# A change to a kernel

A Trainium2 kernel in Tile. Each change is traced through the code before it is run; then its result is given, and at the end why.

## The inputs

From the reference program:

~~~python
D_MODEL = 1024
BATCH = 1
SEQ = 256
DEPTH = 2
MLSTM_HEADS = 4
MLSTM_QK_DIM = 64
MLSTM_V_DIM = 128
MLSTM_CONV = 4
MLSTM_CHUNK = 64
DSA_HEADS = 8
DSA_HEAD_DIM = 64
DSA_LATENT = 128
IDX_HEADS = 8
IDX_DIM = 32
IDX_TOPK_MAX = 256
QUERY_BLOCK = 128
REL_BUCKETS = 32
REL_MAX_DIST = 128
D_FF = 2816
N_EXPERTS = 8
TOP_K = 2
D_FF_EXPERT = 3584
MOE_BLOCK = 256
N_DENSE = (DEPTH + 1) // 2
N_MOE = DEPTH // 2
DN_ALPHA = (2 * DEPTH) ** 0.25
DN_BETA = (8 * DEPTH) ** -0.25
LN_EPS = 1e-5
A_QK = 2 * MLSTM_HEADS * MLSTM_QK_DIM
A_V = MLSTM_HEADS * MLSTM_V_DIM
A_GATE = 2 * MLSTM_HEADS
B_Q = DSA_HEADS * DSA_HEAD_DIM
I_Q = IDX_HEADS * IDX_DIM
PROJ_SIZES = (A_QK, A_V, A_V, A_GATE, B_Q, DSA_LATENT, I_Q, IDX_DIM, IDX_HEADS, D_MODEL, D_MODEL)
D_IN_PROJ = sum(PROJ_SIZES)
kernel_name = 'hybrid_mlstm_dsa_moe_deepnorm'
_drawn_inputs = setup_inputs
def setup_inputs(seed: int = 0) -> dict:
    key = jax.random.key(seed)
    ks = jax.random.split(key, 24)
    nrm = lambda k, shape, sc: jax.random.normal(k, shape, jnp.float32) * sc
    D = D_MODEL
    gate_bias = jnp.stack([nrm(ks[3], (DEPTH, MLSTM_HEADS), 0.1),
                           3.0 + nrm(ks[4], (DEPTH, MLSTM_HEADS), 0.5)], axis=1)
    return {
        'x': nrm(ks[0], (BATCH, SEQ, D), 1.0),
        'w_in': nrm(ks[1], (DEPTH, D, D_IN_PROJ), D ** -0.5),
        'mlstm_conv_w': nrm(ks[2], (DEPTH, MLSTM_CONV, A_QK), MLSTM_CONV ** -0.5),
        'mlstm_gate_bias': gate_bias,
        'mlstm_norm_g': 1.0 + nrm(ks[5], (DEPTH, A_V), 0.02),
        'dsa_kv_norm_g': 1.0 + nrm(ks[6], (DEPTH, DSA_LATENT), 0.02),
        'dsa_w_uk': nrm(ks[7], (DEPTH, DSA_HEADS, DSA_HEAD_DIM, DSA_LATENT), DSA_HEAD_DIM ** -0.5),
        'dsa_w_uv': nrm(ks[8], (DEPTH, DSA_HEADS, DSA_LATENT, DSA_HEAD_DIM), DSA_LATENT ** -0.5),
        'rel_bias': nrm(ks[9], (REL_BUCKETS, DSA_HEADS), 0.5),
        'w_branch_a': nrm(ks[10], (DEPTH, A_V, D), A_V ** -0.5 * DN_BETA),
        'w_branch_b': nrm(ks[11], (DEPTH, B_Q, D), B_Q ** -0.5 * DN_BETA),
        'w_out': nrm(ks[12], (DEPTH, D, D), D ** -0.5 * DN_BETA),
        'ln_g': 1.0 + nrm(ks[13], (DEPTH, 2, D), 0.02),
        'ln_b': nrm(ks[14], (DEPTH, 2, D), 0.02),
        'dense_w_gate': nrm(ks[15], (N_DENSE, D, D_FF), D ** -0.5),
        'dense_w_up': nrm(ks[16], (N_DENSE, D, D_FF), D ** -0.5),
        'dense_w_down': nrm(ks[17], (N_DENSE, D_FF, D), D_FF ** -0.5 * DN_BETA),
        'router_w': nrm(ks[18], (N_MOE, D, N_EXPERTS), D ** -0.5),
        'expert_w_gate': nrm(ks[19], (N_MOE, N_EXPERTS, D, D_FF_EXPERT), D ** -0.5),
        'expert_w_up': nrm(ks[20], (N_MOE, N_EXPERTS, D, D_FF_EXPERT), D ** -0.5),
        'expert_w_down': nrm(ks[21], (N_MOE, N_EXPERTS, D_FF_EXPERT, D), D_FF_EXPERT ** -0.5 * DN_BETA),
    }
def setup_inputs(seed=0):
    import zlib
    import numpy as np
    out = dict(_drawn_inputs(seed))
    spreads = {}
    factors = {'mlstm_norm_g': 8.0, 'dsa_kv_norm_g': 8.0, 'rel_bias': 2.688}
    for name, (base, spread) in spreads.items():
        noise = np.random.default_rng([zlib.crc32(name.encode()), seed]).standard_normal(out[name].shape)
        drawn = base * np.exp(spread * noise) if base else spread * noise
        out[name] = __import__('jax').numpy.asarray(drawn.astype(out[name].dtype))
    for name, factor in factors.items():
        out[name] = (out[name] * factor).astype(out[name].dtype)
    return out
~~~

## The kernel

This version passes the check below. Parts that the changes do not touch are left out, as marked.

~~~python
import math
from contextlib import ExitStack
import numpy as np
import concourse.bacc as bacc
import concourse.bass as bass
import concourse.tile as _tile
from concourse import mybir
from concourse.bass_utils import run_bass_kernel_spmd as _run
from concourse.masks import make_identity
from concourse._compat import with_exitstack
F32 = mybir.dt.float32
F32R = mybir.dt.float32r
# ... lines 13 to 15 left out
OP = mybir.AluOpType
# ... lines 17 to 19 left out
D = 1024
S = 256
DEPTH = 2
KT = D // 128
TT = S // 128
NH_A = 4
DV = 128
NH_B = 8
NI = 8
TOPK = min(256, S // 4)
BUCKETS = 32
MAX_DIST = 128
FF = 2816
FFE = 3584
NE = 8
CH = 512
ALPHA = (2 * DEPTH) ** 0.25
EPS = 1e-5
NEG = -1e30
GONE = -3.0e38
O_QK, O_V, O_O, O_IF, O_BQ, O_BC, O_IQ, O_IK, O_IW, O_GA, O_GB, O_END = (
    0, 512, 1024, 1536, 1544, 2056, 2184, 2440, 2472, 2480, 3504, 4528)
U_SP, U_IQ, U_BQ, U_QK, U_V, U_O, U_GA, U_GB, U_BA, U_BB, U_OUT, U_N = (
    0, 1, 2, 4, 6, 8, 10, 14, 18, 20, 22, 26)
@with_exitstack
def tile_hybrid_decoder(
# ... lines 46 to 65 left out
    out: bass.AP,
):
    nc = tc.nc
    mm = nc.tensor.matmul
    cpool = ctx.enter_context(tc.tile_pool(name="cpool", bufs=1))
    wpool = ctx.enter_context(tc.tile_pool(name="wpool", bufs=1))
    xpool = ctx.enter_context(tc.tile_pool(name="xpool", bufs=1))
    psA = ctx.enter_context(tc.tile_pool(name="psA", bufs=4, space=PSUM))
    psB = ctx.enter_context(tc.tile_pool(name="psB", bufs=4, space=PSUM))
    dpool = ctx.enter_context(tc.tile_pool(name="dpool", bufs=1, space=DRAM))
    def bankA(name, dt=F32):
# ... lines 77 to 91 stand in the diff
                lo = pool.tile([128, 1024], F32R, tag="lo", name=f"{name}_l{i}", bufs=bufs)
                nc.vector.tensor_sub(lo, r, hi.bitcast(F32))
                self.h.append(hi)
                self.l.append(lo)
        def hi(self, o, n):
# ... lines 97 to 113 stand in the diff
    nc.vector.tensor_copy(identr, ident)
    ones = cpool.tile([128, 128], F32, name="ones")
    nc.vector.memset(ones, 1.0)
    onesc = cpool.tile([128, 128], F32, name="onesc")
    nc.vector.memset(onesc, 1.0 / 128.0)
    tri = cpool.tile([128, 128], F32, name="tri")
    nc.gpsimd.affine_select(tri, ones, pattern=[[1, 128]], compare_op=OP.is_gt, fill=0.0,
                            base=0, channel_multiplier=-1)
    cmask = cpool.tile([128, S], F32, name="cmask")
    nc.vector.memset(cmask, 0.0)
    nc.gpsimd.affine_select(cmask[:, 128:], cmask[:, 128:], pattern=[[-1, 128]], compare_op=OP.is_ge,
                            fill=NEG, base=0, channel_multiplier=1)
    nhalf = cpool.tile([128, S], F32, name="nhalf")
    nc.vector.memset(nhalf, -0.5)
    sel = cpool.tile([4, 4, 128], F32, name="sel")
    for h in range(4):
        nc.vector.tensor_copy(sel[:, h, :], ident[0:4, h:h + 1].to_broadcast([4, 128]))
    ones4 = cpool.tile([4, S], F32, name="ones4")
    nc.vector.memset(ones4, 1.0)
    iota128 = cpool.tile([128, 2, 128], F32, name="iota128")
    for b in range(2):
# ... lines 135 to 167 stand in the diff
        b = 2 if n < 64 else 1
        ve = pool.tile([128, n], F32, tag=f"{tag}e", name=f"{tag}e", bufs=b)
        nc.vector.tensor_scalar(ve, var, EPS, None, op0=OP.add)
        rs = pool.tile([128, n], F32, tag=f"{tag}r", name=f"{tag}r", bufs=b)
        nc.gpsimd.tensor_tensor(rs, ve, nhalf[:, :n], op=OP.pow)
        return rs
    def load_ln(l, i, alloc):
        gb = []
        for n, src in (("g", lng), ("b", lnb)):
            t_ = alloc(f"ln{n}{l}{i}")
# ... lines 178 to 193 stand in the diff
            ps = bankB(f"{name}{g}")
            for j in range(4):
# ... lines 196 to 229 stand in the diff
        nc.gpsimd.dma_start(cw, convw[l])
        kg = pool.tile([128, 1], F32, name="kg")
        nc.gpsimd.dma_start(kg, kvg[l])
        ukt = pool.tile([128, 512], F32, name="ukt")
        nc.gpsimd.dma_start(ukt, wuk[l])
        uvt = pool.tile([128, 512], F32, name="uvt")
# ... lines 236 to 242 stand in the diff
        for r in range(4):
            if r % 2:
                nc.vector.tensor_copy(ik[32 * r:32 * r + 32], psp[96:128, 0:S])
            else:
                nc.scalar.copy(ik[32 * r:32 * r + 32], psp[96:128, 0:S])
        iwT = pool.tile([NI, S], F32, tag="s1", name="iwT", bufs=10)
        nc.vector.tensor_scalar(iwT, psp[0:NI, 0:S], 1.0 / 16.0, None, op0=OP.mult)
        irow = pool.tile([4, S], F32, tag="s1", name="irow", bufs=10)
        nc.vector.tensor_scalar(irow, psp[32:36, 0:S], gbs[:, 0:1], None, op0=OP.add)
        frow = pool.tile([4, S], F32, tag="s1", name="frow", bufs=10)
        nc.vector.tensor_scalar(frow, psp[64:68, 0:S], gbs[:, 1:2], None, op0=OP.add)
# ... lines 254 to 264 left out
        for tt in range(TT):
# ... lines 266 to 269 left out
        for tt in range(TT):
            n = 128 * (tt + 1)
            cm = cmask[:, S - n:]
            acc = pool.tile([128, n], F32, tag=f"acc{tt}", name=f"acc{tt}", bufs=1)
            nc.vector.tensor_copy(acc, cm)
            pss = [bankB(f"psc{tt}{r}") for r in range(4)]
# ... lines 276 to 279 left out
            for r in range(4):
                rl = pool.tile([128, 2, S], F32, tag="relu", name=f"relu{tt}{r}", bufs=2)
                nc.scalar.activation(rl[:, :, 0:n], pss[r][:, 0:2 * n].rearrange("p (g s) -> p g s", g=2), AF.Relu)
                for g in range(2):
                    h = 4 * g + r
                    nc.vector.scalar_tensor_tensor(acc, rl[:, g, 0:n], iw[:, tt, h:h + 1], acc,
                                                   op0=OP.mult, op1=OP.add)
            m8 = pool.tile([128, 8], F32, tag="m8", name="m8", bufs=2)
            for _ in range(TOPK // 8):
                nc.vector.max(m8, acc)
                nc.vector.match_replace(acc, m8, acc, -3.4e38)
            nc.vector.tensor_scalar(acc, acc, GONE, NEG, op0=OP.is_gt, op1=OP.mult)
# ... lines 292 to 297 stand in the diff
        for tt in range(TT):
            mm(pms[:, tt:tt + 1], sq[:, tt * 128:(tt + 1) * 128], onesc[:, 0:1], start=True, stop=True)
        rs = rsqrt(pool, pms[:, 0:TT], TT, "kv")
        dg = pool.tile([128, S], F32, tag="s1", name="dg", bufs=10)
        for tt in range(TT):
            nc.vector.tensor_scalar(dg[:, tt * 128:(tt + 1) * 128], ident, rs[:, tt:tt + 1], None, op0=OP.mult)
        prs = bankB("prs")
        mm(prs[:, 0:S], ones, dg, start=True, stop=True)
        ckv = pool.tile([128, S], F32, tag="s1", name="ckv", bufs=10)
        nc.vector.scalar_tensor_tensor(ckv, bcs, kg, prs[:, 0:S], op0=OP.mult, op1=OP.mult)
        KTt = k4("KTt").rearrange("p (j s) -> p j s", j=4)
# ... lines 309 to 315 left out
        for tt in range(TT):
# ... lines 317 to 328 left out
        for tt in range(TT):
# ... lines 330 to 335 left out
            for g in range(2):
# ... lines 337 to 356 left out
                pT = k4(f"pT{tt}{g}")[:, 0:4 * n].rearrange("p (a h q) -> p a h q", h=4, q=128)
# ... lines 358 to 379 left out
        nc.scalar.activation(ab, ab, AF.Exp, scale=-1.0)
# ... lines 381 to 391 left out
        nc.scalar.activation(em, em, AF.Exp, scale=-1.0)
        pcol = bankB("pcol")
        for tt in range(TT):
# ... lines 395 to 401 left out
        for g in range(2):
# ... lines 403 to 405 left out
            for j in range(2):
                h = 2 * g + j
                nc.scalar.activation(DT0[:, h], ps[:, j * S:(j + 1) * S], AF.Exp, bias=cols[:, 0, 0, h:h + 1],
                                     scale=-1.0)
                nc.scalar.activation(DT1[:, h], ps[:, j * S + 128:(j + 1) * S], AF.Exp,
                                     bias=cols[:, 1, 0, h:h + 1], scale=-1.0)
        for blk in (DT0[:, :, 0:128], DT1):
            nc.gpsimd.affine_select(blk, blk, pattern=[[0, 4], [1, 128]], compare_op=OP.is_ge, fill=0.0,
                                    base=0, channel_multiplier=-1)
        qk = k4("qk").rearrange("p (j t) -> p j t", j=4)
        for g in range(2):
# ... lines 417 to 420 left out
            for j in range(2):
# ... lines 422 to 424 left out
                nc.scalar.copy(ub[:, 3:], ps[:, j * S:(j + 1) * S])
                cv = pool.tile([128, S], F32, tag="cv", name=f"cv{jj}", bufs=2)
                nc.vector.tensor_scalar(cv, ub[:, 0:S], cw[:, jj, 0:1], None, op0=OP.mult)
                for tap in range(1, 4):
                    nc.vector.scalar_tensor_tensor(cv, ub[:, tap:tap + S], cw[:, jj, tap:tap + 1], cv,
                                                   op0=OP.mult, op1=OP.add)
# ... lines 431 to 443 stand in the diff
        for h in range(4):
            q = slice(64 * (h % 2), 64 * (h % 2) + 64)
            ps = bankB(f"pst{h}")
            mm(ps[:, 0:S], qk[q, 2 + h // 2, 0:128], qk[q, h // 2, :], start=True, stop=True,
               tile_position=(64 * (h % 2), 0))
            mm(ps[:, S:S + 128], qk[q, 2 + h // 2, 128:256], qk[q, h // 2, 128:256], start=True, stop=True,
               tile_position=(64 * (h % 2), 0))
            P = pool.tile([128, S + 128], F32, tag="PTm", name=f"PTm{h}", bufs=4)
            nc.vector.scalar_tensor_tensor(P[:, 0:S], ps[:, 0:S], 1.0 / 32.0, DT0[:, h], op0=OP.mult, op1=OP.mult)
            nc.vector.scalar_tensor_tensor(P[:, S:], ps[:, S:S + 128], 1.0 / 32.0, DT1[:, h],
                                           op0=OP.mult, op1=OP.mult)
            PTs.append(P)
        ag = []
        us = [wu(U_O, "o0"), wu(U_O + 1, "o1")]
        pss = [bankA("po0"), bankA("po1")]
        proj(pss, us)
        for tt in range(TT):
# ... lines 461 to 464 left out
        for tt in range(TT):
            ya = pool.tile([128, 512], F32, tag="yab", name=f"ya{tt}", bufs=2)
            den = pool.tile([128, 4], F32, tag="den", name=f"den{tt}", bufs=2)
            mv = pool.tile([128, 4, 2], F32, tag="mv", name=f"mv{tt}", bufs=2)
            pn = []
            for g in range(2):
# ... lines 471 to 479 left out
                st = pool.tile([128, 2, 6], F32, tag="gst", name="gst", bufs=2)
# ... lines 481 to 500 left out
        for w, base in (("a", U_GA), ("b", U_GB)):
            for c in range(2):
                us = [wu(base + 2 * c, f"g{w}{c}0"), wu(base + 2 * c + 1, f"g{w}{c}1")]
                pss = [bankA(f"pg{w}{c}{tt}") for tt in range(TT)]
# ... lines 505 to 509 left out
        mg = [k4(f"mg{tt}") for tt in range(TT)]
        for c in range(2):
            for w, base, yT in (("a", U_BA, yaT), ("b", U_BB, ybT)):
                u = wu(base + c, f"br{w}{c}")
                for tt in range(TT):
                    ps = bankA(f"pb{w}{c}{tt}")
                    sl = slice(tt * 128, (tt + 1) * 128)
                    for k in range(4):
                        wh, wl = u.hi(k * 512, 512), u.lo(k * 512, 512)
                        mm(ps, yT[0][:, k, sl], wh, start=(k == 0), stop=False)
                        mm(ps, yT[0][:, k, sl], wl, start=False, stop=False)
                        mm(ps, yT[1][:, k, sl], wh, start=False, stop=(k == 3))
                    t_ = tg[w, c][:, tt]
                    m = mg[tt][:, c * 512:(c + 1) * 512]
                    if w == "a":
                        nc.vector.scalar_tensor_tensor(m, t_, 1.0, ps, op0=OP.add, op1=OP.mult)
# ... lines 526 to 638 stand in the diff
                    k = 4 * g + j
                    nc.tensor.transpose(ps[:, j * 128:(j + 1) * 128], xres[tt][:, k * 128:(k + 1) * 128], ident)
                nc.scalar.copy(xf[:, 4 * g:4 * g + 4, 0:128], ps.rearrange("p (j t) -> p j t", j=4))
            pr = bankB(f"pr{tt}")
            for k in range(KT):
                mm(pr[:, 0:NE], xf[:, k, 0:128], rw[:, k], start=(k == 0), stop=(k == KT - 1))
            nc.vector.tensor_copy(lg[:, tt], pr[:, 0:NE])
        for tt in range(TT):
            nc.scalar.copy(xg[tt][0], xres[tt])
            nc.vector.tensor_sub(xg[tt][1], xres[tt], xg[tt][0].bitcast(F32))
        m8 = pool.tile([128, TT, 8], F32, name="m8")
        ix = pool.tile([128, TT, 8], U32, name="ix")
        for tt in range(TT):
# ... lines 652 to 680 left out
        Ge = pool.tile(shp, F32, name="Ge")
        nc.vector.tensor_tensor(ms[0], ms[0], g0.to_broadcast(shp), op=OP.mult)
        nc.vector.tensor_tensor(Ge, ms[1], ex.to_broadcast(shp), op=OP.mult)
# ... lines 684 to 691 left out
        acc = xres
        for tt in range(TT):
            nc.vector.tensor_scalar(acc[tt], xres[tt], ALPHA, None, op0=OP.mult)
        def gather(es, blk, sfx):
            n = 128 * len(es)
            oh = pool.tile([128, TT, 256], F32R, tag="oh", name=f"oh{sfx}", bufs=2)
            for i, e in enumerate(es):
                for tt in range(TT):
                    nc.vector.tensor_scalar(oh[:, tt, i * 128:(i + 1) * 128], iota128[:, blk],
                                            rank[:, tt, e:e + 1], None, op0=OP.is_equal)
            xe = [(pool.tile([128, KT, 128], F32R, tag="xeh", name=f"xeh{sfx}{i}", bufs=3),
                   pool.tile([128, KT, 128], F32R, tag="xel", name=f"xel{sfx}{i}", bufs=3))
                  for i in range(len(es))]
            for g in range(KT // 2):
                for s in range(2):
                    ps = bankA(f"pga{sfx}{g}{s}")
                    for j in range(2):
                        k = 2 * g + j
                        for tt in range(TT):
                            mm(ps[:, j * n:(j + 1) * n], xg[tt][s][:, k * 128:(k + 1) * 128],
                               oh[:, tt, 0:n], start=(tt == 0), stop=(tt == TT - 1))
                    p4 = ps[:, 0:2 * n].rearrange("p (j i t) -> p j i t", j=2, t=128)
                    for i in range(len(es)):
                        dst = xe[i][s][:, 2 * g:2 * g + 2]
                        if s == 0:
                            nc.scalar.copy(dst, p4[:, :, i])
# ... lines 718 to 785 stand in the diff
def _cols(w, width):
    k, n = w.shape
    return [_k256(w[:, i:i + width]) for i in range(0, n, width)]
def _half(w):
    out = []
    for i in range(0, w.shape[1], 512):
        for a in range(0, w.shape[0], 512):
            out.append(_k256(w[a:a + 512, i:i + 512]))
    return out
def _pack(x, w_in, mlstm_conv_w, mlstm_gate_bias, mlstm_norm_g, dsa_kv_norm_g, dsa_w_uk, dsa_w_uv, rel_bias,
# ... lines 796 to 798 left out
    for l in range(DEPTH):
        w = w_in[l]
        sp = np.zeros((D, 128), w.dtype)
# ... lines 802 to 805 left out
        us = [_k256(np.concatenate([sp, w[:, O_BC:O_IQ]], axis=1))]
        us += _cols(w[:, O_IQ:O_IK], 256)
        us += _cols(w[:, O_BQ:O_BC], 256)
        us += _cols(w[:, O_QK:O_V], 256)
        us += _half(w[:, O_V:O_O])
        us += _half(w[:, O_O:O_IF])
        us += _half(w[:, O_GA:O_GB])
        us += _half(w[:, O_GB:O_END])
        us += _half(w_branch_a[l])
        us += _half(w_branch_b[l])
# ... lines 816 to 827 stand in the diff
            w.reshape(NE, 2, 4, 128, FFE // CH, CH).transpose(0, 4, 1, 3, 2, 5)).reshape(NE, FFE // CH, 2, 128, 2048))
    ex.append(np.ascontiguousarray(
        expert_w_down[0].reshape(NE, FFE // CH, 2, 2, 128, D).transpose(0, 1, 2, 4, 3, 5)
    ).reshape(NE, FFE // CH, 2, 128, 2048))
    dist = np.maximum(255 - np.arange(512), 0)
    exact = BUCKETS // 2
    ratio = np.log(np.maximum(dist, 1).astype(np.float32) / np.float32(exact)) / np.float32(
        math.log(MAX_DIST / exact))
    large = np.minimum(exact + (ratio * np.float32(BUCKETS - exact)).astype(np.int32), BUCKETS - 1)
# ... lines 837 to 839 left out
    return dict(
        x=c(x[0]),
        xt=c(_k256(x[0].T)),
        wmix=np.stack(mix),
# ... lines 844 to 849 left out
        relb=c(rel_bias),
        bucket1h=onehot,
        lng=c(ln_g),
        lnb=c(ln_b),
        wdense=np.stack(dn),
        router=c(router_w[0].reshape(KT, 128, NE).transpose(1, 0, 2)),
        egate=ex[0],
        eup=ex[1],
        edown=ex[2],
# ... lines 859 to 869 left out
~~~

## The check

Each version is built for the chip and then run in the instruction-level simulator with its race detector on. The run must end, and the outputs must be finite and agree with the reference within bounds. A version can fail by a data race, a semaphore race, a deadlock, NaN or inf, wrong values, a read of memory that it has not written, or a refusal by the build. The simulator fills memory that was never written with NaN and refuses most reads of bytes that still belong to an earlier tile. Tile gives a tile its slot at its first write; tiles of one tag take their slots in the order in which the code first writes them, while other ready work may be reordered; a deadlock over slots is found when the kernel is built.

## Change 1, to the kernel above

~~~diff
--- before.py
+++ after.py
@@ -77,15 +77,28 @@
         return psA.tile([128, 512], dt, tag="A", name=name)
     def bankB(name, dt=F32):
         return psB.tile([128, 512], dt, tag="B", name=name)
-    def load(src, name, pool=None, bufs=4):
-        raw = (pool or wpool).tile([128, 2048], F32, tag="raw", name=f"{name}_r", bufs=bufs)
-        nc.sync.dma_start(raw, src)
+    NRAW, NHL = 4, 4
+    ring = {"pool": None, "raw": 0, "hl": 0, "iraw": 0, "ihl": 0}
+    def extend(pool, raw, hl):
+        ring.update(pool=pool, raw=raw, hl=hl, iraw=0, ihl=0)
+    def pick(kind, shared):
+        n = ring[kind] + shared
+        i = ring["i" + kind] % n
+        ring["i" + kind] += 1
+        return (ring["pool"], ring[kind]) if i < ring[kind] else (wpool, shared)
+    def load(src, name, parts=1):
+        pool, bufs = pick("raw", NRAW)
+        raw = pool.tile([128, 2048], F32, tag="raw", name=f"{name}_r", bufs=bufs)
+        n = 2048 // parts
+        for p in range(parts):
+            nc.sync.dma_start(raw[:, p * n:(p + 1) * n], src[:, p * n:(p + 1) * n])
         return raw
     class Unit:
-        def __init__(self, raw, name, pool=None, bufs=4):
-            pool = pool or wpool
+        def __init__(self, src, name, parts=1):
+            raw = load(src, name, parts)
             self.h, self.l = [], []
             for i in range(2):
+                pool, bufs = pick("hl", NHL)
                 r = raw[:, i * 1024:(i + 1) * 1024]
                 hi = pool.tile([128, 1024], F32R, tag="hi", name=f"{name}_h{i}", bufs=bufs)
                 nc.scalar.copy(hi, r)
@@ -97,17 +110,14 @@
             return self.h[o // 1024][:, o % 1024:o % 1024 + n]
         def lo(self, o, n):
             return self.l[o // 1024][:, o % 1024:o % 1024 + n]
-    def unit(src, name):
-        return Unit(load(src, name), name)
     def mm3(ps, lh, ll, rh, rl, start, stop):
         mm(ps, lh, rh, start=start, stop=False)
         mm(ps, lh, rl, start=False, stop=False)
         mm(ps, ll, rh, start=False, stop=stop)
-    def new_x(name):
-        return [xpool.tile([128, D], F32, tag="xres", name=f"{name}{tt}", bufs=3) for tt in range(TT)]
-    xres = new_x("x0")
-    xraw = wpool.tile([128, 2048], F32, tag="raw", name="xt_r", bufs=4)
-    nc.sync.dma_start(xraw, xt)
+    xraw = wpool.tile([128, 2048], F32, tag="raw", name="xt_r", bufs=NRAW)
+    for p in range(2):
+        nc.sync.dma_start(xraw[:, p * 1024:(p + 1) * 1024], xt[:, p * 1024:(p + 1) * 1024])
+    xres = [xpool.tile([128, D], F32, name=f"xres{tt}") for tt in range(TT)]
     ident = cpool.tile([128, 128], F32, name="ident")
     make_identity(nc, ident)
     identr = cpool.tile([128, 128], F32R, name="identr")
@@ -135,33 +145,37 @@
         nc.gpsimd.iota(iota128[:, b], pattern=[[1, 128]], base=128 * b, channel_multiplier=0,
                        allow_small_or_imprecise_dtypes=True)
     bias_d = dpool.tile([NH_B, 512], F32, name="bias_d")
-    t1 = cpool.tile([128, NH_B, S], F32, name="t1")
+    t1 = cpool.tile([128, NH_B, S], F32, tag="t1", name="t1")
     relt = cpool.tile([BUCKETS, NH_B], F32, name="relt")
-    b1h = xpool.tile([BUCKETS, 512], F32, tag="xres", name="b1h", bufs=3)
-    nc.gpsimd.dma_start(relt, relb)
-    nc.gpsimd.dma_start(b1h, bucket1h)
-    pbias = bankB("pbias")
-    mm(pbias[:NH_B, :], relt, b1h, start=True, stop=True)
-    brow = xpool.tile([NH_B, 512], F32, tag="xres", name="brow", bufs=3)
-    nc.vector.tensor_copy(brow, pbias[:NH_B, :])
-    nc.gpsimd.dma_start(bias_d, brow)
-    flip = xpool.tile([128, 128], F32, tag="xres", name="flip", bufs=3)
-    nc.gpsimd.affine_select(flip, ones, pattern=[[1, 128]], compare_op=OP.is_equal, fill=0.0,
-                            base=-127, channel_multiplier=1)
-    for g in range(4):
-        t1r = xpool.tile([128, 2, S], F32, tag="xres", name=f"t1r{g}", bufs=3)
-        nc.gpsimd.dma_start(t1r, bass.AP(tensor=bias_d.tensor, offset=bias_d.offset + 1024 * g,
-                                         ap=[[1, 128], [512, 2], [1, S]]))
-        ps = bankB(f"pt1{g}")
-        mm(ps, flip, t1r.rearrange("p h s -> p (h s)"), start=True, stop=True)
-        nc.scalar.copy(t1[:, 2 * g:2 * g + 2].rearrange("p h s -> p (h s)"), ps)
+    def build_bias(k4):
+        b1h = k4("b1h")[:BUCKETS, 0:512]
+        nc.gpsimd.dma_start(relt, relb)
+        nc.gpsimd.dma_start(b1h, bucket1h)
+        flip = k4("flip")[:, 0:128]
+        nc.gpsimd.affine_select(flip, ones, pattern=[[1, 128]], compare_op=OP.is_equal, fill=0.0,
+                                base=-127, channel_multiplier=1)
+        pbias = bankB("pbias")
+        mm(pbias[:NH_B, :], relt, b1h, start=True, stop=True)
+        brow = k4("brow")[:NH_B, 0:512]
+        nc.vector.tensor_copy(brow, pbias[:NH_B, :])
+        nc.gpsimd.dma_start(bias_d, brow)
+        for g in range(2):
+            t1r = k4(f"t1r{g}").rearrange("p (h s) -> p h s", h=4)
+            nc.gpsimd.dma_start(t1r, bass.AP(tensor=bias_d.tensor, offset=bias_d.offset + 2048 * g,
+                                             ap=[[1, 128], [512, 4], [1, S]]))
+            for j in range(2):
+                ps = bankB(f"pt1{g}{j}")
+                mm(ps, flip, t1r[:, 2 * j:2 * j + 2].rearrange("p h s -> p (h s)"), start=True, stop=True)
+                h = 4 * g + 2 * j
+                nc.scalar.copy(t1[:, h:h + 2].rearrange("p h s -> p (h s)"), ps)
     def new_xT():
         return (xpool.tile([128, KT, S], F32R, tag="xTh", name="xTh"),
                 xpool.tile([128, KT, S], F32R, tag="xTl", name="xTl"))
     xT = new_xT()
-    nc.scalar.copy(xT[0].rearrange("p k t -> p (k t)"), xraw)
-    nc.vector.tensor_sub(xT[1].rearrange("p k t -> p (k t)"), xraw,
-                         xT[0].bitcast(F32).rearrange("p k t -> p (k t)"))
+    for p in range(2):
+        xi = xraw[:, p * 1024:(p + 1) * 1024].rearrange("p (k t) -> p k t", t=S)
+        nc.scalar.copy(xT[0][:, 4 * p:4 * p + 4], xi)
+        nc.vector.tensor_sub(xT[1][:, 4 * p:4 * p + 4], xi, xT[0][:, 4 * p:4 * p + 4].bitcast(F32))
     for tt in range(TT):
         nc.gpsimd.dma_start(xres[tt], x[tt * 128:(tt + 1) * 128])
     def rsqrt(pool, var, n, tag):
@@ -178,16 +192,25 @@
             nc.gpsimd.dma_start(t_, src[l, i].partition_broadcast(128))
             gb.append(t_)
         return gb
-    def layer_norm(pool, y, gb, dst):
+    def add_stats(pool, tt, srcs):
         st = pool.tile([128, 2, 6], F32, tag="lnst", name="lnst", bufs=2)
-        for c in range(2):
-            nc.vector.bn_stats(st[:, c], y[:, c * 512:(c + 1) * 512])
+        for c, ps in srcs:
+            xc = xres[tt][:, c * 512:(c + 1) * 512]
+            if ps is not None:
+                nc.vector.scalar_tensor_tensor(xc, xc, ALPHA, ps, op0=OP.mult, op1=OP.add)
+            nc.vector.bn_stats(st[:, c], xc)
+        return st
+    def layer_norm(pool, tt, st, gb):
         mv = pool.tile([128, 2], F32, tag="lnmv", name="lnmv", bufs=2)
         nc.vector.bn_aggr(mv, st)
         rs = rsqrt(pool, mv[:, 1:2], 1, "ln")
-        nc.vector.tensor_scalar(dst, y, mv[:, 0:1], rs, op0=OP.subtract, op1=OP.mult)
-        nc.vector.tensor_mul(dst, dst, gb[0])
-        nc.vector.tensor_add(dst, dst, gb[1])
+        xc = [xres[tt][:, c * 512:(c + 1) * 512] for c in range(2)]
+        for c in range(2):
+            nc.vector.scalar_tensor_tensor(xc[c], xc[c], mv[:, 0:1], gb[0][:, c * 512:(c + 1) * 512],
+                                           op0=OP.subtract, op1=OP.mult)
+        for c in range(2):
+            nc.vector.scalar_tensor_tensor(xc[c], xc[c], rs, gb[1][:, c * 512:(c + 1) * 512],
+                                           op0=OP.mult, op1=OP.add)
     def transpose_split(src, dst, tt, name, scale=1.0):
         nk = src.shape[1] // 128
         for g in range(nk // 4):
@@ -196,34 +219,46 @@
                 k = 4 * g + j
                 nc.tensor.transpose(ps[:, j * 128:(j + 1) * 128], src[:, k * 128:(k + 1) * 128], ident)
             p4 = ps.rearrange("p (j t) -> p j t", j=4)
-            hi = dst[0][:, 4 * g:4 * g + 4, tt * 128:(tt + 1) * 128]
-            lo = dst[1][:, 4 * g:4 * g + 4, tt * 128:(tt + 1) * 128]
+            sl = slice(0, 128) if tt is None else slice(tt * 128, (tt + 1) * 128)
+            hi = dst[0][:, 4 * g:4 * g + 4, sl]
+            lo = dst[1][:, 4 * g:4 * g + 4, sl]
             nc.scalar.activation(hi, p4, AF.Copy, scale=scale)
             if scale == 1.0:
                 nc.vector.tensor_sub(lo, p4, hi.bitcast(F32))
             else:
                 nc.vector.scalar_tensor_tensor(lo, p4, scale, hi.bitcast(F32), op0=OP.mult, op1=OP.subtract)
-    def mixer(l, pool, xres, xT):
-        xh, xl = cur = xT
+    def mixer(l, pool, poolk, xT):
+        xh, xl = xT
         def k4(name, dt=F32):
-            return pool.tile([128, 1024], dt, tag="k4", name=name, bufs=11)
+            return poolk.tile([128, 1024], dt, tag="k4", name=name, bufs=12)
         def projT(ps, u, col):
             for k in range(KT):
                 o = k * 256 + col
                 mm3(ps, u.hi(o, 128), u.lo(o, 128), xh[:, k], xl[:, k], k == 0, k == KT - 1)
-        def proj(pss, us):
-            xh, xl = cur
-            for a in range(2):
-                for tt in range(TT):
-                    for k in range(4):
-                        kk = 4 * a + k
-                        sl = slice(tt * 128, (tt + 1) * 128)
-                        wh, wl = us[a].hi(k * 512, 512), us[a].lo(k * 512, 512)
-                        mm(pss[tt], xh[:, kk, sl], wh, start=(kk == 0), stop=False)
-                        mm(pss[tt], xh[:, kk, sl], wl, start=False, stop=False)
-                        mm(pss[tt], xl[:, kk, sl], wh, start=False, stop=(kk == KT - 1))
-        def wu(i, name):
-            return unit(wmix[l, i], f"{name}{l}")
+        def xlhs(i, k, tt):
+            return xT[i][:, k, tt * 128:(tt + 1) * 128]
+        def proj(pss, us, lhs=xlhs, t_outer=False):
+            order = [(a, tt) for tt in range(TT) for a in range(2)] if t_outer else \
+                [(a, tt) for a in range(2) for tt in range(TT)]
+            for a, tt in order:
+                for k in range(4):
+                    kk = 4 * a + k
+                    wh, wl = us[a].hi(k * 512, 512), us[a].lo(k * 512, 512)
+                    mm(pss[tt], lhs(0, kk, tt), wh, start=(kk == 0), stop=False)
+                    mm(pss[tt], lhs(0, kk, tt), wl, start=False, stop=False)
+                    mm(pss[tt], lhs(1, kk, tt), wh, start=False, stop=(kk == KT - 1))
+        def wu(i, name, parts=1):
+            return Unit(wmix[l, i], f"{name}{l}", parts)
+        def values():
+            us = [wu(U_V, "v0"), wu(U_V + 1, "v1")]
+            pss = [bankA("pv0"), bankA("pv1")]
+            proj(pss, us, t_outer=True)
+            for tt in range(TT):
+                nc.scalar.copy(vt[:, tt, :, 0:DV], pss[tt].rearrange("p (h d) -> p h d", h=4))
+        vt = pool.tile([128, TT, 4, DV + 1], F32, name="vt")
+        nc.vector.memset(vt[:, :, :, DV:DV + 1], 1.0)
+        if l:
+            values()
         gbs = pool.tile([4, 2], F32, name="gbs")
         nc.gpsimd.dma_start(gbs, gbias[l])
         cw = pool.tile([128, 4, 4], F32, name="cw")
@@ -236,7 +271,7 @@
         nc.gpsimd.dma_start(uvt, wuv[l])
         ng = pool.tile([128, 512], F32, name="ng")
         nc.gpsimd.dma_start(ng, normg[l].partition_broadcast(128))
-        u = wu(U_SP, "sp")
+        u = wu(U_SP, "sp", 1 if l else 2)
         psp = bankA("psp")
         projT(psp[:, 0:S], u, 0)
         ik = pool.tile([128, S], F32, tag="s1", name="ik", bufs=10)
@@ -292,6 +327,8 @@
             smr = pool.tile([128, n], F32R, tag=f"smr{tt}", name=f"smr{tt}", bufs=1)
             nc.vector.tensor_tensor(smr, acc, cm, op=OP.add)
             selm.append(smr)
+        if not l:
+            build_bias(k4)
         sq = pool.tile([128, S], F32, tag="s1", name="sq", bufs=10)
         nc.vector.tensor_mul(sq, bcs, bcs)
         pms = bankB("pms")
@@ -431,13 +468,8 @@
                 th = pool.tile([128, S], F32, tag="th", name=f"th{jj}", bufs=2)
                 nc.scalar.activation(th, cv, AF.Tanh, scale=0.5)
                 nc.vector.scalar_tensor_tensor(qk[:, jj], th, 1.0, cv, op0=OP.add, op1=OP.mult)
-        vt = pool.tile([128, TT, 4, DV + 1], F32, name="vt")
-        nc.vector.memset(vt[:, :, :, DV:DV + 1], 1.0)
-        us = [wu(U_V, "v0"), wu(U_V + 1, "v1")]
-        pss = [bankA("pv0"), bankA("pv1")]
-        proj(pss, us)
-        for tt in range(TT):
-            nc.scalar.copy(vt[:, tt, :, 0:DV], pss[tt].rearrange("p (h d) -> p h d", h=4))
+        if not l:
+            values()
         yaT = (k4("yaTh", F32R).rearrange("p (j t) -> p j t", j=4),
                k4("yaTl", F32R).rearrange("p (j t) -> p j t", j=4))
         PTs = []
@@ -526,113 +558,147 @@
                     else:
                         nc.vector.scalar_tensor_tensor(t_, t_, 1.0, ps, op0=OP.add, op1=OP.mult)
                         nc.vector.tensor_add(m, m, t_)
-        mT = new_xT()
-        for tt in range(TT):
-            transpose_split(mg[tt], mT, tt, f"tm{tt}", scale=0.5)
-        cur = mT
         gb = load_ln(l, 0, k4)
-        ys = [k4(f"y{tt}") for tt in range(TT)]
+        mT = [[k4(f"mT{tt}{i}", F32R).rearrange("p (k t) -> p k t", t=128) for i in range(2)] for tt in range(TT)]
+        for tt in range(TT):
+            transpose_split(mg[tt], mT[tt], None, f"tm{tt}", scale=0.5)
+        sts = [None] * TT
+        held = []
         for c in range(2):
             us = [wu(U_OUT + 2 * c, f"wo{c}0"), wu(U_OUT + 2 * c + 1, f"wo{c}1")]
             pss = [bankA(f"pwo{c}{tt}") for tt in range(TT)]
-            proj(pss, us)
-            for tt in range(TT):
-                cs = slice(c * 512, (c + 1) * 512)
-                nc.vector.scalar_tensor_tensor(ys[tt][:, cs], xres[tt][:, cs], ALPHA, pss[tt],
-                                               op0=OP.mult, op1=OP.add)
-        xn = new_x(f"xm{l}")
-        for tt in range(TT):
-            layer_norm(pool, ys[tt], gb, xn[tt])
-        return xn
-    def to_T(xn):
+            proj(pss, us, lambda i, k, tt: mT[tt][i][:, k], t_outer=(c == 1))
+            held.append(pss)
+        for tt in range(TT):
+            st = add_stats(pool, tt, [(c, held[c][tt]) for c in range(2)])
+            layer_norm(pool, tt, st, gb)
+    def to_T():
         xT = new_xT()
         for tt in range(TT):
-            transpose_split(xn[tt], xT, tt, f"tx{tt}")
+            transpose_split(xres[tt], xT, tt, f"tx{tt}")
         return xT
-    def ffn_chunk(pool, gus, dus, width, lhs, pdown, first, last, name):
-        nkc = width // 128
-        ntt = len(lhs)
-        pgu = {}
-        for w in range(2):
-            for a, u in enumerate(gus[w]):
-                nk = KT // len(gus[w])
-                for tt in range(ntt):
-                    if a == 0:
-                        pgu[w, tt] = bankA(f"p{w}{tt}{name}")[:, 0:width]
-                    ps = pgu[w, tt]
-                    xh, xl = lhs[tt]
-                    for k in range(nk):
-                        kk = nk * a + k
-                        wh, wl = u().hi(k * width, width), u().lo(k * width, width)
-                        mm(ps, xh(kk), wh, start=(kk == 0), stop=False)
-                        mm(ps, xh(kk), wl, start=False, stop=False)
-                        mm(ps, xl(kk), wh, start=False, stop=(kk == KT - 1))
-        hTs = []
-        for tt in range(ntt):
-            h = pool.tile([128, 512], F32, tag="hh", name=f"h{name}{tt}", bufs=2)[:, 0:width]
-            nc.scalar.activation(h, pgu[0, tt], AF.Silu)
-            nc.vector.tensor_mul(h, h, pgu[1, tt])
-            pT = bankA(f"pT{name}{tt}")
-            for k in range(nkc):
+    class Lazy:
+        def __init__(self, src, name):
+            self.src, self.name, self.val = src, name, None
+        def __call__(self):
+            if self.val is None:
+                self.val = Unit(self.src, self.name)
+            return self.val
+    def ffn_stream(pool, items):
+        def gate_up(it, w, tt, a):
+            us, width = it["us"][w], it["width"]
+            nk = KT // len(us)
+            if a == 0:
+                it["p", w, tt] = bankA(f"p{w}{tt}{it['name']}")[:, 0:width]
+            ps = it["p", w, tt]
+            xh, xl = it["lhs"][tt]
+            u = us[a]()
+            for k in range(nk):
+                kk = nk * a + k
+                wh, wl = u.hi(k * width, width), u.lo(k * width, width)
+                mm(ps, xh(kk), wh, start=(kk == 0), stop=False)
+                mm(ps, xh(kk), wl, start=False, stop=False)
+                mm(ps, xl(kk), wh, start=False, stop=(kk == KT - 1))
+        def hidden(it, tt):
+            width = it["width"]
+            h = pool.tile([128, 512], F32, tag="hh", name=f"h{it['name']}{tt}", bufs=2)[:, 0:width]
+            nc.scalar.activation(h, it["p", 0, tt], AF.Silu)
+            nc.vector.tensor_mul(h, h, it["p", 1, tt])
+            it["h", tt] = h
+        def turn(it, tt):
+            width, h = it["width"], it["h", tt]
+            pT = bankA(f"pT{it['name']}{tt}")
+            for k in range(width // 128):
                 nc.tensor.transpose(pT[:, k * 128:(k + 1) * 128], h[:, k * 128:(k + 1) * 128], ident)
-            hh = pool.tile([128, 512], F32R, tag="hTh", name=f"hTh{name}{tt}", bufs=2)
-            hl = pool.tile([128, 512], F32R, tag="hTl", name=f"hTl{name}{tt}", bufs=2)
+            hh = pool.tile([128, 512], F32R, tag="hTh", name=f"hTh{it['name']}{tt}", bufs=2)
+            hl = pool.tile([128, 512], F32R, tag="hTl", name=f"hTl{it['name']}{tt}", bufs=2)
             nc.scalar.copy(hh[:, 0:width], pT[:, 0:width])
             nc.vector.tensor_sub(hl[:, 0:width], pT[:, 0:width], hh[:, 0:width].bitcast(F32))
-            hTs.append((hh, hl))
-        for a, u in enumerate(dus):
+            it["hT", tt] = (hh, hl)
+        def down(it, tt, a):
+            hh, hl = it["hT", tt]
+            u, pd = it["us"][2][a](), it["pdown"][tt]
+            nkc = it["width"] // 128
+            for k in range(2):
+                kk = 2 * a + k
+                ks = slice(kk * 128, (kk + 1) * 128)
+                st = it["first"] and kk == 0
+                sp = it["last"] and kk == nkc - 1
+                for c in range(2):
+                    o = k * 1024 + c * 512
+                    mm(pd[c], hh[:, ks], u.hi(o, 512), start=st, stop=False)
+                    mm(pd[c], hh[:, ks], u.lo(o, 512), start=False, stop=False)
+                for c in range(2):
+                    mm(pd[c], hl[:, ks], u.hi(k * 1024 + c * 512, 512), start=False, stop=sp)
+        prev, post = None, None
+        for it in items:
+            ntt, na = len(it["lhs"]), len(it["us"][0])
+            if it.get("pre"):
+                it["pre"]()
             for tt in range(ntt):
-                hh, hl = hTs[tt]
-                for k in range(2):
-                    kk = 2 * a + k
-                    ks = slice(kk * 128, (kk + 1) * 128)
-                    st = first and kk == 0
-                    sp = last and kk == nkc - 1
-                    for c in range(2):
-                        o = k * 1024 + c * 512
-                        mm(pdown[tt][c], hh[:, ks], u().hi(o, 512), start=st, stop=False)
-                        mm(pdown[tt][c], hh[:, ks], u().lo(o, 512), start=False, stop=False)
-                    for c in range(2):
-                        mm(pdown[tt][c], hl[:, ks], u().hi(k * 1024 + c * 512, 512), start=False, stop=sp)
-    class Lazy:
-        def __init__(self, src, name, loader=unit):
-            self.src, self.name, self.val, self.loader = src, name, None, loader
-        def __call__(self):
-            if self.val is None:
-                self.val = self.loader(self.src, self.name)
-            return self.val
-    def dense(l, pool, xres, xT):
+                for a in range(na):
+                    gate_up(it, 0, tt, a)
+                    if prev and (tt, a) == (0, 0):
+                        turn(prev, ntt - 1)
+            if prev:
+                for tt in range(ntt):
+                    for a in range(len(prev["us"][2])):
+                        down(prev, tt, a)
+                if prev.get("evac"):
+                    prev["evac"]()
+            for tt in range(ntt):
+                for a in range(na):
+                    gate_up(it, 1, tt, a)
+                    if (tt, a) == (1, 0):
+                        turn(it, 0)
+                hidden(it, tt)
+            if prev and prev.get("post"):
+                prev["post"]()
+            prev = it
+        na = len(prev["us"][2])
+        if ntt == 2:
+            for tt in range(2):
+                for a in range(na):
+                    down(prev, tt, a)
+                    if (tt, a) == (0, 0):
+                        turn(prev, 1)
+        else:
+            turn(prev, 0)
+            for a in range(na):
+                down(prev, 0, a)
+        for k in ("evac", "post"):
+            if prev.get(k):
+                prev[k]()
+    def dense(l, pool, xT):
+        extend(pool, 3, 4)
         gb = load_ln(l, 1, lambda n: pool.tile([128, D], F32, tag="lngb", name=n, bufs=2))
         xh, xl = xT
         lhs = [(lambda k, t=tt: xh[:, k, t * 128:(t + 1) * 128], lambda k, t=tt: xl[:, k, t * 128:(t + 1) * 128])
                for tt in range(TT)]
         pdown = [[bankB(f"pd{tt}{c}") for c in range(2)] for tt in range(TT)]
-        nchunk = (FF + CH - 1) // CH
+        items = []
         o = 0
-        for ci in range(nchunk):
-            width = min(CH, FF - ci * CH)
+        widths = [FF % CH] * (FF % CH > 0) + [CH] * (FF // CH)
+        for ci, width in enumerate(widths):
             ng = width // 256
-            names = [f"fg{ci}", f"fu{ci}", f"fd{ci}"]
-            us = [[Lazy(wdense[o + w * ng + i], f"{names[w]}{i}") for i in range(ng)] for w in range(3)]
+            us = [[Lazy(wdense[o + w * ng + i], f"f{'gud'[w]}{ci}{i}") for i in range(ng)] for w in range(3)]
             o += 3 * ng
-            ffn_chunk(pool, us[0:2], us[2], width, lhs, pdown, ci == 0, ci == nchunk - 1, f"d{ci}")
-        xn = new_x(f"xf{l}")
-        for tt in range(TT):
-            y = pool.tile([128, D], F32, tag="yd", name=f"yd{tt}", bufs=2)
-            for c in range(2):
-                cs = slice(c * 512, (c + 1) * 512)
-                nc.vector.scalar_tensor_tensor(y[:, cs], xres[tt][:, cs], ALPHA, pdown[tt][c],
-                                               op0=OP.mult, op1=OP.add)
-            layer_norm(pool, y, gb, xn[tt])
-        return xn
-    def moe(l, pool, xres):
+            items.append(dict(us=us, width=width, lhs=lhs, pdown=pdown, name=f"d{ci}", first=ci == 0,
+                              last=ci == len(widths) - 1))
+        ffn_stream(pool, items)
+        for tt in range(TT):
+            st = add_stats(pool, tt, [(c, pdown[tt][c]) for c in range(2)])
+            layer_norm(pool, tt, st, gb)
+        extend(None, 0, 0)
+    def moe(l, pool, poolw):
+        extend(poolw, 4, 2)
         rw = pool.tile([128, KT, NE], F32, name="rw")
         nc.gpsimd.dma_start(rw, router)
         xgt = new_xT()
         xg = [[xgt[s].rearrange("p k t -> p (k t)")[:, tt * D:(tt + 1) * D] for s in range(2)] for tt in range(TT)]
         lg = pool.tile([128, TT, NE], F32, name="lg")
         for tt in range(TT):
-            xf = pool.tile([128, KT, S], F32, tag="raw", name=f"xf{tt}", bufs=2)
+            xf = pool.tile([128, KT, 128], F32, tag="xeh", name=f"xf{tt}", bufs=3)
             for g in range(2):
                 ps = bankB(f"txr{tt}{g}")
                 for j in range(4):
@@ -718,68 +784,87 @@
                         else:
                             nc.vector.tensor_copy(dst, p4[:, :, i])
             return oh, xe
-        def expert(e, oh, xe, i, sfx, wl):
-            pT = bankA(f"poh{sfx}", F32R)
-            for tt in range(TT):
-                nc.tensor.transpose(pT[:, tt * 128:(tt + 1) * 128], oh[:, tt, i * 128:(i + 1) * 128], identr)
-            oht = pool.tile([128, S], F32R, tag="oht", name=f"oht{sfx}", bufs=2)
-            nc.scalar.copy(oht, pT[:, 0:S])
-            xh, xl = xe
-            lhs = [(lambda k: xh[:, k], lambda k: xl[:, k])]
-            pdown = [[bankB(f"pd{sfx}{c}") for c in range(2)]]
-            for ci in range(FFE // CH):
-                us = [[Lazy(w[e, ci, j], f"e{n}{sfx}{ci}{j}", wl) for j in range(2)]
-                      for n, w in (("g", egate), ("u", eup), ("d", edown))]
-                ffn_chunk(pool, us[0:2], us[2], CH, lhs, pdown, ci == 0, ci == FFE // CH - 1, f"{sfx}c{ci}")
-            yh = pool.tile([128, D], F32R, tag="yh", name=f"yh{sfx}")
-            yl = pool.tile([128, D], F32R, tag="yl", name=f"yl{sfx}")
-            for c in range(2):
-                cs = slice(c * 512, (c + 1) * 512)
-                nc.scalar.copy(yh[:, cs], pdown[0][c])
-                nc.vector.tensor_sub(yl[:, cs], pdown[0][c], yh[:, cs].bitcast(F32))
-            for tt in range(TT):
+        def expert(e, src, i, sfx, pre):
+            oh, xe = {}, {}
+            box = {}
+            pdown = [[None, None]]
+            def lhs(s):
+                return lambda k: src["xe"][i][s][:, k]
+            def turn_oh():
+                pT = bankA(f"poh{sfx}", F32R)
+                for tt in range(TT):
+                    nc.tensor.transpose(pT[:, tt * 128:(tt + 1) * 128], src["oh"][:, tt, i * 128:(i + 1) * 128],
+                                        identr)
+                oht = pool.tile([128, S], F32R, tag="oht", name=f"oht{sfx}", bufs=2)
+                nc.scalar.copy(oht, pT[:, 0:S])
+                box["oht"] = oht
+                for c in range(2):
+                    pdown[0][c] = bankB(f"pd{sfx}{c}")
+            def evac():
+                yh = pool.tile([128, D], F32R, tag="yh", name=f"yh{sfx}")
+                yl = pool.tile([128, D], F32R, tag="yl", name=f"yl{sfx}")
                 for c in range(2):
                     cs = slice(c * 512, (c + 1) * 512)
-                    ps = bankA(f"psc{sfx}{tt}{c}")
-                    mm(ps, oht[:, tt * 128:(tt + 1) * 128], yh[:, cs], start=True, stop=False)
-                    mm(ps, oht[:, tt * 128:(tt + 1) * 128], yl[:, cs], start=False, stop=True)
-                    nc.vector.scalar_tensor_tensor(acc[tt][:, cs], ps, Ge[:, tt, e:e + 1], acc[tt][:, cs],
-                                                   op0=OP.mult, op1=OP.add)
-        cntr = [0]
-        def moe_unit(src, name):
-            cntr[0] += 1
-            if cntr[0] % 3 == 0:
-                raw = load(src, name, pool, 2)
-            else:
-                raw = load(src, name)
-            if cntr[0] % 2:
-                return Unit(raw, name)
-            return Unit(raw, name, pool, 3)
-        for p in range(NE // 2):
-            oh, xe = gather((2 * p, 2 * p + 1), 0, f"p{p}")
-            for i in range(2):
-                expert(2 * p + i, oh, xe[i], i, f"e{2 * p + i}", moe_unit)
+                    nc.scalar.copy(yh[:, cs], pdown[0][c])
+                    nc.vector.tensor_sub(yl[:, cs], pdown[0][c], yh[:, cs].bitcast(F32))
+                box["y"] = yh, yl
+            def post():
+                yh, yl = box["y"]
+                for tt in range(TT):
+                    for c in range(2):
+                        cs = slice(c * 512, (c + 1) * 512)
+                        ps = bankA(f"psc{sfx}{tt}{c}")
+                        ot = box["oht"][:, tt * 128:(tt + 1) * 128]
+                        mm(ps, ot, yh[:, cs], start=True, stop=False)
+                        mm(ps, ot, yl[:, cs], start=False, stop=True)
+                        nc.vector.scalar_tensor_tensor(acc[tt][:, cs], ps, Ge[:, tt, e:e + 1], acc[tt][:, cs],
+                                                       op0=OP.mult, op1=OP.add)
+            items = []
+            n = FFE // CH
+            for ci in range(n):
+                us = [[Lazy(w[e, ci, j], f"e{m}{sfx}{ci}{j}") for j in range(2)]
+                      for m, w in (("g", egate), ("u", eup), ("d", edown))]
+                it = dict(us=us, width=CH, lhs=[(lhs(0), lhs(1))], pdown=pdown, name=f"{sfx}c{ci}", first=ci == 0,
+                          last=ci == n - 1)
+                if ci == 0:
+                    it["pre"] = pre
+                if ci == 1:
+                    it["pre"] = turn_oh
+                if ci == n - 1:
+                    it["evac"], it["post"] = evac, post
+                items.append(it)
+            return items
+        def run_experts(groups, blk, sfx):
+            items = []
+            for g, es in enumerate(groups):
+                src = {}
+                def pre(src=src, es=es, g=g):
+                    src["oh"], src["xe"] = gather(es, blk, f"{sfx}{g}")
+                for i, e in enumerate(es):
+                    items += expert(e, src, i, f"{sfx}e{e}", pre if i == 0 else None)
+            ffn_stream(pool, items)
+        run_experts([(2 * p, 2 * p + 1) for p in range(NE // 2)], 0, "a")
+        gbt = cpool.tile([128, 2, D], F32, tag="t1", name="gbt")
+        gb = load_ln(l, 1, lambda n: gbt[:, "gb".index(n[2])])
         over = nc.values_load(cnti[0:1, 0:1], min_val=0, max_val=S)
         with tc.If(over > 128):
-            for e in range(NE):
-                oh, xe = gather((e,), 1, f"q{e}")
-                expert(e, oh, xe[0], 0, f"f{e}", unit)
-        gb = load_ln(l, 1, lambda n: pool.tile([128, KT, 128], F32, tag="xeh", name=n, bufs=3).rearrange(
-            "p k t -> p (k t)"))
-        for tt in range(TT):
-            xn = xpool.tile([128, D], F32, tag="xres", name=f"xn{tt}", bufs=3)
-            layer_norm(pool, acc[tt], gb, xn)
-            nc.sync.dma_start(out[tt * 128:(tt + 1) * 128], xn)
-    with tc.tile_pool(name="mix0", bufs=1) as pool:
-        xn = mixer(0, pool, xres, xT)
-    xT = to_T(xn)
-    with tc.tile_pool(name="ffn0", bufs=1) as pool:
-        xn = dense(0, pool, xn, xT)
-    xT = to_T(xn)
-    with tc.tile_pool(name="mix1", bufs=1) as pool:
-        xn = mixer(1, pool, xn, xT)
-    with tc.tile_pool(name="moe", bufs=1) as pool:
-        moe(1, pool, xn)
+            run_experts([(e,) for e in range(NE)], 1, "b")
+        for tt in range(TT):
+            st = add_stats(pool, tt, [(c, None) for c in range(2)])
+            layer_norm(pool, tt, st, gb)
+            nc.sync.dma_start(out[tt * 128:(tt + 1) * 128], xres[tt])
+    def phase(name):
+        return tc.tile_pool(name=name, bufs=1, reuse_waits="tile")
+    with phase("mix0") as pool, phase("mix0k") as poolk:
+        mixer(0, pool, poolk, xT)
+    xT = to_T()
+    with phase("ffn0") as pool:
+        dense(0, pool, xT)
+    xT = to_T()
+    with phase("mix1") as pool, phase("mix1k") as poolk:
+        mixer(1, pool, poolk, xT)
+    with phase("moew") as poolw, phase("moe") as pool:
+        moe(1, pool, poolw)
 def _k256(w):
     k, n = w.shape
     return w.reshape(k // 128, 128, n).transpose(1, 0, 2).reshape(128, -1)
@@ -816,12 +901,13 @@
         us += _half(w_out[l])
         mix.append(np.stack(us))
     dn = []
-    for c in range(0, FF, CH):
-        wd = min(CH, FF - c)
+    c = 0
+    for wd in [FF % CH] * (FF % CH > 0) + [CH] * (FF // CH):
         for w in (dense_w_gate[0], dense_w_up[0]):
             dn += _half(w[:, c:c + wd]) if wd == 512 else _cols(w[:, c:c + wd], 256)
         for a in range(c, c + wd, 256):
             dn.append(_k256(dense_w_down[0, a:a + 256]))
+        c += wd
     ex = []
     for w in (expert_w_gate[0], expert_w_up[0]):
         ex.append(np.ascontiguousarray(
~~~

### Trace

1. The hunks in order.
- `pick`, `extend`, `load`, `Unit`: the tags `raw`, `hi`, `lo` alternate between a phase pool and `wpool`. Some loads become two DMAs.
- `xres`: two fixed tiles in `xpool` replace the three-slot rotation. `xraw` loads in halves.
- `build_bias`: moved into mixer 0, with `k4` tiles and `bankB`; `t1` gets its own tag.
- `add_stats` and `layer_norm`: in place on `xres`.
- `transpose_split`: accepts `tt=None`.
- Mixer: `k4` moves to `poolk` with 12 slots, `values()` runs early for l=1, `mT` lives in `k4`, and four A banks are held for the out projection.
- `ffn_stream`: software pipelining over A and B banks and `hh`, `hTh`, `hTl`.
- `dense`: the narrow chunk comes first, and host packing is reordered to match.
- `moe`: expert closures, `poolw`, `gbt` in tag `t1`. Phases use `reuse_waits="tile"`.

2. `pick`. With pool None, `ring[kind]` is 0, so n=4 and every pick returns `(wpool, 4)`. In dense, `extend(pool, 3, 4)`: hl picks 0..3 go to the phase pool and 4..7 to `wpool`, then repeat. A `Unit` takes two hi/lo pairs, so eight slots hold four units. In moe it is 2+4=6 slots, three units. Can a stage need more live units? `gate_up` for one w holds at most two (`us[0]`, `us[1]`), and `down` holds two; `Lazy` builds each at first use. Two fit on every trip, the mixer's four `wpool` slots included.

3. `parts`. `u = wu(U_SP, "sp", 1 if l else 2)` writes columns 0:1024 and 1024:2048 before the `hi` copies read the same halves. `xraw` is split likewise. Each half is 4 x 256 columns, and `xT[0][:, 4 * p:4 * p + 4]` covers k 0..3 and 4..7, so all eight are written.

4. `xres` tiles carry distinct names `xres0` and `xres1` and no tag. Would they share one slot of a `bufs=1` pool? Each call passes its own name, and none shares a tag explicitly. If the default tag came from the variable, two live tiles would contend; the printed lines do not decide this. It is a residual doubt.

5. `build_bias`. `b1h` and `flip` are written before `pbias` and the flip matmuls; `brow` goes to `bias_d`, then `t1r`. For g=0 the offset is 0 and heads 0..3 are read at step 512; for g=1 it is 2048 and heads 4..7. The largest column is 127+255=382, below 512. j=0,1 give h=0,2,4,6, so all eight heads of `t1` are filled. The tracker orders the DRAM write and read through `bias_d.tensor`, which both accesses name. The first visible `k4` use afterwards is `KTt`. The five temporaries are dead by the last copy, leaving room among 12. The lines that read `t1` are left out, but `build_bias` comes before `KTt` and the attention loops.

6. Norm. `add_stats` gives xc = ALPHA*xc + ps, then statistics. `layer_norm` computes (x-mean)*g, then *rs + b: the same function as (x-mean)*rs*g+b. `rs` comes from statistics taken before the in-place write. Each vector operation has at most one PSUM tensor input, which respects the Trainium skill's PSUM page, where two would make the second read as zeros.

7. End of the mixer. Live `k4`: `yaT` 2, `ybT` 2, `tg` 4, `mg` 2, making 10; `gb` brings 12, exactly the slots. `mT` needs four: `yaT`, `ybT`, `tg` are last read by the branch loop before it, and none of those reads depends on `mT`. Does `gb` block anything? It is read only in `layer_norm`, but 12 minus `gb` and `mg` leaves 8 slots for four `mT`, so no cycle forms.

8. Out projection. `held` keeps pwo00, pwo01, pwo10, pwo11: four A banks, all of psA. Between them runs no other `bankA`; `transpose_split` takes `bankB`. `add_stats` then drains them. With `t_outer`, tt=0 runs kk 0..7 in its bank, with start at kk=0 and stop at 7. Each group has its own bank, so no `first_mm` clears another group's bits.

9. `ffn_stream` in dense, A banks. Chunk 0: p00, p01, p10 are held; `hidden(0)` frees p00 and p10. p11 and pT0 follow; `hidden(1)` frees p01 and p11. Chunk 1: p00', pT1 for the previous chunk, p01'. The peak is four or fewer, and each new bank waits only on earlier work. `hTh` has two slots: one from `turn(it,0)`, one from the next trip's `turn(prev,1)`, both read by `down` before the next `turn(it,0)`. `hh` has two: h0 is read by `turn(it,0)` before the next chunk's `hidden`. At the end, `down(prev,0,0)` runs, `turn(prev,1)` follows, then `down` for tt=1: hT[1] exists before its read.

10. Chunk widths. 2816%512=256, so 256 then five of 512. First chunk: one unit per matrix, nk=8 at width 256. The host walks the same list, with `_cols` for 256 and `_half` for 512. `first` sets start on kk 0 of chunk 0; `last` with kk=3 stops. Units total 3+5*6=33 on both sides. Four `pdown` banks fill psB, and nothing else in dense asks for B.

11. Experts. `turn_oh` at ci=1 creates `pdown[0][c]`. The first `down` for ci=0 runs in trip ci=1, after `pre`; the list object is shared, so the banks are present. `evac` runs at the next expert's ci=0, before its own `turn_oh`, so B banks and single `yh`/`yl` do not collide: `post` reads `yh` in that same trip, and the next `evac` is seven trips on. Does `gather` for pair p+1 need `xeh` slots still read? It is `pre` of the next item; the previous item's `gate_up` is already issued, and its `turn`, `down`, `evac` and `post`, which remain, read no `xeh`. Three slots for two tiles therefore suffice. After the last trip ntt=1, so `turn`, `down`, `evac`, `post` follow in that order. Default arguments in `pre` bind `src`, `es`, `g`.

12. Space in moe. cpool: 5x512 + 1024 + 1024 + 2048 + 1024 + 1024 + 8192 + 32 = 16928. wpool: 32768+16384+16384=65536. xpool: 8192+8192+8192=24576. poolw: 32768+8192+8192=49152. moe's large tags: xeh 12288, xel 12288, oh 4096, oht 2048, yh, yl 4096 each, hh, hTh, hTl 4096 each, total 51200. The sum is 207392 against the Trainium skill's roughly 208 KiB usable per partition (SBUF page). That leaves about 5,400 bytes for tiles such as `rw` (256) and 64-byte statistics. Lines 652 to 680 are left out, so this margin is unproved, though the printed ones are tiny. The mixer trades one `k4` slot for one `xres` slot, 4096 each way.

13. `gbt` has shape [128,2,1024], 8192 bytes, the same as `t1`, and its DMA waits for the release of `t1`, last used in mixer 1. `n[2]` of "lng11" is g and of "lnb11" is b. Both halves are written before the `If`, read after it. `reuse_waits="tile"` is a builder option; its name suggests waits per reused tile.

14. Weighing. No race, missing write or slot cycle was found. The riskiest new access is `down` on a delayed chunk, closed by `turn(prev, ntt - 1)` coming before it in every trip. Remaining doubts are the margin of about 5,400 bytes in moe, the default tags of `xres` and the phase option. A pass is the forecast.

Verdict before the run: it passes the check (chance of passing: 82 in 100).

### Result

The version passed the check.

## Why change 1 passed

A near version deadlocked:

~~~text
DeadlockException: Deadlock detected!
Tile xehb00_13796 (needed by I-13792, BassTileConditionalBlock from kernel.py::850) is waiting for a slot of tag 'xeh' of pool 'moe' (bufs=3); only 1 of that tag's slots is held (by lng11_13774), but this control-flow block can't start until as many are free as its body uses.
If the tiles on a line above must be live at the same time, raise bufs= for their tag or give some of them another tag.
  line 952, in kernel: with _tile.TileContext(nc) as tc:
~~~

From that version to this one:

~~~diff
--- before.py
+++ after.py
@@ -146,5 +146,5 @@
                        allow_small_or_imprecise_dtypes=True)
     bias_d = dpool.tile([NH_B, 512], F32, name="bias_d")
-    t1 = cpool.tile([128, NH_B, S], F32, name="t1")
+    t1 = cpool.tile([128, NH_B, S], F32, tag="t1", name="t1")
     relt = cpool.tile([BUCKETS, NH_B], F32, name="relt")
     def build_bias(k4):
@@ -845,6 +845,6 @@
             ffn_stream(pool, items)
         run_experts([(2 * p, 2 * p + 1) for p in range(NE // 2)], 0, "a")
-        gb = load_ln(l, 1, lambda n: pool.tile([128, KT, 128], F32, tag="xe" + "hl"[n[2] == "b"], name=n, bufs=3).rearrange(
-            "p k t -> p (k t)"))
+        gbt = cpool.tile([128, 2, D], F32, tag="t1", name="gbt")
+        gb = load_ln(l, 1, lambda n: gbt[:, "gb".index(n[2])])
         over = nc.values_load(cnti[0:1, 0:1], min_val=0, max_val=S)
         with tc.If(over > 128):
~~~

The easiest place to break is the gain and bias of the last layer norm. Change 1 loads them before `with tc.If(over > 128)` and reads them after it, so their tile is live across the whole block. The message states the rule: the block "can't start until as many are free as its body uses".

The near version took `lng11` from tag `xeh` of pool `moe` with `bufs=3`. The body, `run_experts([(e,) for e in range(NE)], 1, "b")`, gathers eight times and writes one `xeh` tile each time, so it likely claims all 3 slots; the message does not print the count. One was held by `lng11_13774`, leaving 2. That slot is released only after the norm, which follows the `If`, so neither could go first. `lnb11` likely held a slot of `xel` in the same way; the message does not name it.

Here `gbt = cpool.tile([128, 2, D], F32, tag="t1", name="gbt")` uses a tag that no printed body line touches. `gbt` and `t1` are both 8192 bytes, and `tag="t1"` on `t1` makes the sharing explicit.

The kernel before the change used `xeh` for the pair but loaded it after the `If`. That placement protected it.

On a chip. No chip run of this version is shown, and a pass in the simulator leaves that open.

The trace in hindsight. The forecast was right. Steps 9, 11 and 13 carried it. Step 13 places `gbt` in `t1`, a tag the printed body does not use, and notes "written before the `If`, read after it", which holds in the near version too, but it never asks how many slots the block must find free. That is the question the near version fails, so the closure is incomplete.

The recount agrees: 33 units, 207392 bytes, about 5,400 left.

The pass settles step 4's doubt about the `xres` slots, step 12's margin over left-out lines, and that the build accepts the phase option. Steps 7 and 13 rested partly on left-out lines for `tg` and for the last use of `t1`.

To carry over. When a tile's load moves from after a `tc.If` to before it while its read stays after, check that its tag is not one the block's body allocates from, or that `bufs=` leaves as many of that tag's slots free as the body uses, because the block can't start until then.
